# A change to a kernel

A Trainium2 kernel in Tile. Each change is traced through the code before it is run; then its result is given, and at the end why.

## The inputs

From the reference program:

~~~python
D_MODEL = 1024
BATCH = 1
SEQ = 512
DEPTH = 1
CTX_LEN = 256
GRID_W = 64
D_FOURIER = D_MODEL // 2
FOURIER_GROUPS = 4
FOURIER_GROUP_DIM = D_FOURIER // FOURIER_GROUPS
D_REC = D_MODEL - D_FOURIER
REC_HEADS = 4
REC_HEAD_DIM = D_REC // REC_HEADS
CHUNK = 64
SUB_CHUNK = 16
N_EXPERTS = 16
EC_CAPACITY_FACTOR = 2
D_EXPERT = 2816
NORM_EPS = 1e-6
D_IN = D_FOURIER + 5 * D_REC
N_ADA = 6
kernel_name = "hybrid_fnet_hgrn2_ec_moe_dit"
_drawn_inputs = setup_inputs
def setup_inputs(seed: int = 0) -> dict:
    key = jax.random.key(seed)
    ks = jax.random.split(key, 20)
    nrm = lambda k, shape, s: jax.random.normal(k, shape, jnp.float32) * s
    D = D_MODEL
    return {
        "x": nrm(ks[0], (BATCH, SEQ, D), 1.0),
        "c": nrm(ks[1], (BATCH, D), 1.0),
        "ctx": nrm(ks[2], (BATCH, CTX_LEN, D), 1.0),
        "c_ctx": nrm(ks[3], (D,), 1.0),
        "w_ada": nrm(ks[4], (DEPTH, D, N_ADA * D), 0.5 * D ** -0.5),
        "b_ada": nrm(ks[5], (DEPTH, N_ADA * D), 0.01),
        "g_mix": 1.0 + nrm(ks[6], (DEPTH, D), 0.02),
        "w_in": nrm(ks[7], (DEPTH, D, D_IN), D ** -0.5),
        "w_fourier": nrm(ks[8], (DEPTH, FOURIER_GROUPS, FOURIER_GROUP_DIM, FOURIER_GROUP_DIM), FOURIER_GROUP_DIM ** -0.5),
        "lb_logits": nrm(ks[9], (DEPTH + 1, 2, D_REC), 0.5),
        "g_rec": 1.0 + nrm(ks[10], (DEPTH, D_REC), 0.02),
        "w_out": nrm(ks[11], (DEPTH, D, D), D ** -0.5),
        "g_ffn": 1.0 + nrm(ks[12], (DEPTH, D), 0.02),
        "w_router": nrm(ks[13], (DEPTH, D, N_EXPERTS), D ** -0.5),
        "w_exp_gate": nrm(ks[14], (DEPTH, N_EXPERTS, D, D_EXPERT), D ** -0.5),
        "w_exp_up": nrm(ks[15], (DEPTH, N_EXPERTS, D, D_EXPERT), D ** -0.5),
        "w_exp_down": nrm(ks[16], (DEPTH, N_EXPERTS, D_EXPERT, D), D_EXPERT ** -0.5),
        "g_final": 1.0 + nrm(ks[17], (D,), 0.02),
    }
def setup_inputs(seed=0):
    import zlib
    import numpy as np
    out = dict(_drawn_inputs(seed))
    spreads = {}
    factors = {'ctx': 8.0,
     'c_ctx': 8.0,
     'b_ada': 5.599,
     'g_mix': 8.0,
     'lb_logits': 8.0,
     'g_rec': 8.0,
     'g_ffn': 8.0,
     'g_final': 2.871}
    for name, (base, spread) in spreads.items():
        noise = np.random.default_rng([zlib.crc32(name.encode()), seed]).standard_normal(out[name].shape)
        drawn = base * np.exp(spread * noise) if base else spread * noise
        out[name] = __import__('jax').numpy.asarray(drawn.astype(out[name].dtype))
    for name, factor in factors.items():
        out[name] = (out[name] * factor).astype(out[name].dtype)
    return out
~~~

## The kernel

This version passes the check below. Parts that the changes do not touch are left out, as marked.

~~~python
from contextlib import ExitStack
import numpy as np
import concourse.bass as bass
from concourse import mybir
from concourse._compat import with_exitstack
from concourse.masks import make_identity
F32 = mybir.dt.float32
F32R = mybir.dt.float32r
BF16 = mybir.dt.bfloat16
I32 = mybir.dt.int32
AF = mybir.ActivationFunctionType
ALU = mybir.AluOpType
AX = mybir.AxisListType
PSUM = bass.MemoryType.PSUM
P = 128
S = 512
CT = 256
D = 1024
NK = D // P
NH = 4
NE = 16
CAP = 64
DE = 2816
HALF = DE // 2
EPS = 1e-6
NROW = HALF // P
NSLOT_L = 7
NSLOT_R = 4
LAG = 6
FILL = 1.5
FILL1 = 2.5
C_COND = 0
C_BADA = 16
C_GMIX = 64
C_GFFN = 72
C_GREC = 80
C_LB = 84
C_WR = 100
C_WF = 228
C_SMALL = 740
K_CC = 0
K_SC = 128
K_MASK = 256
K_IOTA = 448
K_TRI = 512
K_ALL = 640
NPOS = S // 2 + 1
NEV = S // 4 + 1
def raw(ap, offset, dims):
    return bass.AP(ap.tensor, ap.offset + offset, [list(ap.ap[0])] + [list(d) for d in dims])
@with_exitstack
def hybrid_kernel(ctx: ExitStack, tc, x, ctxt, small, const, pos, w_ada, b_ada, w_in, w_out,
                  wg, wu, wd, g_final, out):
    nc = tc.nc
    nv, ns, ng, nt = nc.vector, nc.scalar, nc.gpsimd, nc.tensor
    ALL = slice(None)
    front = ExitStack()
    front.enter_context(tc.manual_schedule(engines={mybir.EngineType.PE}))
    ps = ctx.enter_context(tc.tile_pool(name="ps", bufs=1, space=PSUM))
    NB = {"acc": 4, "c": 2, "m": 1, "z": 1}
    def bank(tag, name):
        return ps.tile([P, 512], F32, tag=tag, bufs=NB[tag], name=name)
    pz = ctx.enter_context(tc.tile_pool(name="pz", bufs=1, side="left"))
    pk = tc.alloc_tile_pool(name="pk", bufs=1, side="left")
    p1b = tc.alloc_tile_pool(name="p1b", bufs=1, side="left")
    wst = tc.alloc_tile_pool(name="wst", bufs=1, side="right")
    hl = tc.alloc_tile_pool(name="hl", bufs=1, side="right")
    pc = tc.alloc_tile_pool(name="pc", bufs=1, side="left")
    sm = pz.tile([P, C_SMALL], F32, name="sm")
    ns.dma_start(sm, small)
    cst = pz.tile([P, K_ALL], F32, name="cst")
    ns.dma_start(cst, const)
    ident = pz.tile([P, P], F32, name="ident")
    make_identity(nc, ident)
    ones = pz.tile([P, 8], F32, name="ones")
    ng.memset(ones, 1.0)
    mhalf = pz.tile([P, 8], F32, name="mhalf")
    ng.memset(mhalf, -0.5)
    gt2b = pz.tile([P, 512], F32, name="gt2b")
    mask = cst[:, K_MASK:K_MASK + 192].rearrange("p (l t) -> p l t", l=6).bitcast(I32)
    one = ones[:, 0:1]
    def rms_scale(r_out, ss, n, width):
        nv.tensor_scalar(r_out, ss, 1.0 / width, EPS, op0=ALU.mult, op1=ALU.add)
        ng.tensor_tensor(r_out, r_out, mhalf[:, :n], op=ALU.pow)
    xlat = pk.tile([P, 4, D], F32, tag="rows", name="xlat")
    xctx = p1b.tile([P, 2, D], F32, tag="u", name="xctx")
    RB, SB = 4, 4
    def raw_tile(name):
        return wst.tile([P, 2, 512], F32, tag="raw", bufs=RB, name=name)
    def load_seg(col, kk, name):
        w = raw_tile(name)
        nc.sync.dma_start(w, w_in[kk * 256:(kk + 1) * 256, col:col + 512]
                          .rearrange("(a p) f -> p a f", p=P))
        return w
    def split_tile(w, name, low=None):
        wh = wst.tile([P, 2, 512], F32R, tag="wh", bufs=SB, name=f"{name}h")
        wl = wst.tile([P, 2, 512], F32R, tag="wl", bufs=SB, name=f"{name}l")
        ns.copy(wh, w)
        (low or nv).tensor_tensor(wl, w, wh.bitcast(F32), op=ALU.subtract)
        return wh, wl
    def mm3(o, a, b, start, stop):
        nt.matmul(o, lhsT=a[0], rhs=b[0], start=start, stop=False)
        nt.matmul(o, lhsT=a[1], rhs=b[0], start=False, stop=False)
        nt.matmul(o, lhsT=a[0], rhs=b[1], start=False, stop=stop)
    def pick(pair, sl):
        return (pair[0][sl], pair[1][sl])
    for i in range(4):
        nc.sync.dma_start(xlat[:, i, :], x[i * P:(i + 1) * P])
    cs = pz.tile([P, NK, 32], F32, name="cs")
    ng.memset(cs, 0.0)
    cond = sm[:, C_COND:C_COND + 16].rearrange("p (k r) -> p k r", r=2)
    csig = pz.tile([P, NK, 2], F32, name="csig")
# ... lines 113 to 115 left out
    def ada_mm(acc, k, j, w, n):
        nt.matmul(acc[32 * j:32 * j + 32, :n], lhsT=cs[:, k, :], rhs=w,
                  start=(k == 0), stop=(k == NK - 1), tile_position=(0, 32 * j))
    a1 = pz.tile([P, 2, NK], F32, name="a1")
    sh1 = pz.tile([P, 2, NK], F32, name="sh1")
    def ada_first(hf):
        acc = bank("z", f"adaA{hf}")
        hs = slice(hf * 4, hf * 4 + 4)
        for k in range(NK):
            w = wst.tile([P, 2, 512], F32, tag="wh" if k % 2 else "wl", bufs=SB, name=f"adaw{hf}_{k}")
# ... lines 126 to 129 left out
        row = pc.tile([P, 256], F32, tag="gcc", bufs=2, name=f"adar{hf}")
        nv.tensor_copy(row, acc[:, :256])
        tp = bank("m", f"adaT{hf}")
# ... lines 133 to 140 left out
        t = pc.tile([P, 2, 4], F32, tag="adat", bufs=2, name=f"adat{hf}")
# ... lines 142 to 145 left out
    fq = p1b.tile([P, NH, 3, S], F32, tag="fq", name="xT_")
    xT = fq.rearrange("p h a s -> p (h a s)").rearrange("p (k n) -> p k n", n=S + CT)
    ssq = pz.tile([P, 6], F32, name="ssq")
    rr = pz.tile([P, 6], F32, name="rr")
    def norm_rows(i, rows):
        junk = p1b.tile([P, D], F32, tag="gg", name=f"junk{i}")
        ns.activation(junk, rows, AF.Square, accum_out=ssq[:, i:i + 1])
        rms_scale(rr[:, i:i + 1], ssq[:, i:i + 1], 1, D)
        nv.tensor_scalar(rows, rows, rr[:, i:i + 1], None, op0=ALU.mult)
# ... lines 155 to 157 left out
        tp = bank("acc", f"xTp{k}")
# ... lines 159 to 164 left out
    hlat = (hl.tile([P, NK, S], F32R, name="hlat_h"), hl.tile([P, NK, S], F32R, name="hlat_l"))
    hctx = (pc.tile([P, NK, CT], F32R, name="hctx_h"), pc.tile([P, NK, CT], F32R, name="hctx_l"))
    def modulate(dst, k, r):
        src = xT[:, k, :S] if r == 0 else xT[:, k, S:]
        nv.tensor_scalar(src, src, a1[:, r, k:k + 1], sh1[:, r, k:k + 1], op0=ALU.mult, op1=ALU.add)
        ns.copy(dst[0][:, k, :], src)
        nv.tensor_tensor(dst[1][:, k, :], src, dst[0][:, k, :].bitcast(F32), op=ALU.subtract)
    lbl = sm[:, C_LB:C_LB + 16].rearrange("p (l q) -> p l q", l=2)
    lb = pz.tile([P, 2, NH], F32, name="lb")
    omlb = pz.tile([P, 2, NH], F32, name="omlb")
    lbt = pz.tile([P, 2, 8], F32, name="lbt")
    lbm = pz.tile([P, 8], F32, name="lbm")
# ... lines 177 to 184 left out
        def __init__(self, name, col, rows, with_ctx, low=None):
            self.name, self.col, self.rows, self.with_ctx = name, col, rows, with_ctx
            self.al, self.low = None, low
            self.loaded = {}
        def load(self, kk):
            self.loaded[kk] = load_seg(self.col, kk, f"{self.name}{kk}r")
        def units(self, kk):
            if kk not in self.loaded:
                self.load(kk)
            if self.al is None:
                self.al = [bank("acc", f"{self.name}_l{i}") for i in range(4)]
                self.ac = [bank("c", f"{self.name}_c{i}") for i in range(2)] if self.with_ctx else []
            w2 = split_tile(self.loaded.pop(kk), f"{self.name}{kk}", self.low)
            for a in range(2):
                k = 2 * kk + a
                st, sp = k == 0, k == NK - 1
                w = pick(w2, (ALL, a))
                for i in range(4):
                    cb = slice(i * P, (i + 1) * P)
                    if self.rows:
                        mm3(self.al[i], pick(hlat, (ALL, k, cb)), w, st, sp)
                    else:
                        mm3(self.al[i], pick(w, (ALL, cb)), pick(hlat, (ALL, k)), st, sp)
                    yield
                if self.with_ctx and self.rows:
                    for i in range(2):
                        mm3(self.ac[i], pick(hctx, (ALL, k, slice(i * P, (i + 1) * P))), w, st, sp)
                        yield
                elif self.with_ctx:
                    for i in range(4):
                        cb = slice(i * P, (i + 1) * P)
                        mm3(self.ac[i // 2][:, (i % 2) * CT:(i % 2 + 1) * CT],
                            pick(w, (ALL, cb)), pick(hctx, (ALL, k)),
                            st and i % 2 == 0, sp and i % 2 == 1)
                        if i % 2:
                            yield
        def step(self, kk):
            for _ in self.units(kk):
                pass
    class AdaGroup:
        def __init__(self, g):
            self.g, self.acc = g, None
        def step(self, k):
            g = self.g
            if self.acc is None:
                self.acc = bank("z", f"ada{g}")
            w = (adabuf[0][:, 0:2], adabuf[0][:, 2:4], adabuf[1])[k % 3]
            nc.sync.dma_start(w, w_ada[k * P:(k + 1) * P, g * 2048:(g + 1) * 2048]
                              .rearrange("p (a d) -> p a d", a=2))
            for j in range(4):
                ada_mm(self.acc, k, j, w[:, j // 2, (j % 2) * 512:(j % 2 + 1) * 512], 512)
        def finish(self):
            g = self.g
            brow = pc.tile([P, 512], F32, tag="gcc", bufs=2, name=f"brow{g}")
# ... lines 239 to 242 left out
            row = pc.tile([P, 512], F32, tag="gcc", bufs=2, name=f"adag{g}")
# ... lines 244 to 273 left out
        tp = bank("c", f"xTc{k}")
# ... lines 275 to 282 left out
    fq = p1b.tile([P, NH, 3, S], F32, tag="fq", name="fq")
# ... lines 284 to 286 left out
    v_lat = [p1b.tile([P, 512], F32, name=f"v{i}") for i in range(4)]
    s0 = p1b.tile([P, 2, NH, P], F32, name="s0")
    v_ctx = [pc.tile([P, 512], F32, name=f"vc{i}") for i in range(2)]
    fctx = [pc.tile([P, NH, CT], F32, name=f"fctx{d}") for d in range(2)]
    def gates_ctx(d, seg):
        for b in range(2):
            hs = slice(2 * b, 2 * b + 2)
            ns.activation(fctx[d][:, hs, :], seg.ac[b].rearrange("p (h n) -> p h n", h=2), AF.Sigmoid)
            for i in (2 * b, 2 * b + 1):
                nv.tensor_scalar(fctx[d][:, i, :], fctx[d][:, i, :], omlb[:, d, i:i + 1],
                                 lb[:, d, i:i + 1], op0=ALU.mult, op1=ALU.add)
    def gates_lat(d, seg, i):
        ns.activation(fq[:, i, d, :], seg.al[i], AF.Sigmoid)
        nv.tensor_scalar(fq[:, i, d, :], fq[:, i, d, :], omlb[:, d, i:i + 1], lb[:, d, i:i + 1],
                         op0=ALU.mult, op1=ALU.add)
    zero = pc.tile([P, CT], F32, name="zero")
    ng.memset(zero, 0.0)
    def ctx_states(d):
        gs = []
        for b in range(2):
            g = pc.tile([P, 2, CT], F32, tag="gcc", bufs=2, name=f"gcc{d}_{b}")
# ... lines 308 to 315 left out
        for b in range(2):
# ... lines 317 to 320 left out
            kt = pc.tile([P, 4, P], F32, tag="kct", name=f"kct{d}_{b}")
# ... lines 322 to 329 left out
            ns.activation(s0[:, d, 2 * b:2 * b + 2, :], so[:, :2 * P].rearrange("p (a e) -> p a e", a=2),
                          AF.Copy, scale=-1.0)
            yield
    adabuf = (pk.tile([P, 4, D], F32, tag="rows", name="adabuf0"),
              p1b.tile([P, 2, D], F32, tag="gg", name="adabuf1"))
# ... lines 335 to 339 left out
    for i in range(4):
        ns.copy(v_lat[i], sv.al[i])
    for i in range(2):
        ns.copy(v_ctx[i], sv.ac[i])
    gt1b = pk.tile([P, D], F32, tag="gt1", name="gt1b")
    arow1, atp = ag1.finish()
    sh2 = pz.tile([P, NK], F32, name="sh2")
    nv.tensor_copy(sh2.rearrange("p (j i) -> p j i", j=2), atp[:, 2:4, :])
    for j in range(2):
        src = arow1[32 * j:32 * j + 1, :]
        ns.dma_start(gt1b[:, j * 512:(j + 1) * 512],
                     bass.AP(src.tensor, src.offset, [list(src.ap[0]), [0, P], [1, 512]]))
    for kk in range(4):
        sff.step(kk)
# ... lines 354 to 359 left out
    a2 = pz.tile([P, NK], F32, name="a2")
    nv.scalar_tensor_tensor(a2.rearrange("p (j i) -> p j i", j=2), atp[:, 0:2, :], 1.0,
                            sm[:, C_GFFN:C_GFFN + 8].rearrange("p (j i) -> p j i", j=2),
                            op0=ALU.add, op1=ALU.mult)
    for j in range(2):
        src = arow2[64 + 32 * j:65 + 32 * j, :]
        ns.dma_start(gt2b[64 * j:64 * j + 64, :],
                     bass.AP(src.tensor, src.offset, [list(src.ap[0]), [0, 64], [1, 512]]))
    cst0 = ctx_states(0)
    next(cst0)
    for kk in range(4):
        for n, _ in enumerate(sfb.units(kk)):
            if kk > 0 and n % 8 == 4:
                next(cst0, None)
    for _ in cst0:
        pass
# ... lines 376 to 380 left out
    class Filler:
        def __init__(self):
            self.q = []
        def add(self, name, gen):
            self.q.append((name, gen))
        def take(self, n):
            while n > 0 and self.q:
                try:
                    next(self.q[0][1])
                    n -= 1
                except StopIteration:
                    self.q.pop(0)
        def until(self, name):
            while any(nm == name for nm, _ in self.q):
                self.take(1)
    fill = Filler()
    def seg_units(seg):
        for kk in range(4):
            yield from seg.units(kk)
    def g_units():
        yield from seg_units(sg)
        for i in range(NH):
            ns.activation(gg[:, i, :], sg.al[i], AF.Sigmoid)
            nv.scalar_tensor_tensor(gg[:, i, :], sg.al[i], sm[:, C_GREC + i:C_GREC + i + 1], gg[:, i, :],
                                    op0=ALU.mult, op1=ALU.mult)
    gg = p1b.tile([P, NH, S], F32, tag="gg", name="gg")
    fill.add("g", g_units())
    for _ in ctx_states(1):
        fill.take(3)
    pc.release()
    ph = tc.alloc_tile_pool(name="ph", bufs=1, side="left")
    mr = pk.tile([P, 2, NH, S], F32R, tag="rows", name="mr")
    mrh = [mr[:, 0, h, :] for h in range(NH)]
    mrl = [mr[:, 1, h, :] for h in range(NH)]
    HEADS = {}
    def head_scores(h):
        f, q = fq[:, h, 0:2, :], fq[:, h, 2, :]
        X = ph.tile([P, 4, S], F32, tag="X", bufs=2, name=f"X{h}")
        ns.activation(X[:, 0, :], f[:, 0, :], AF.Identity, bias=one, scale=-1.0)
        ns.activation(X[:, 3, :], f[:, 1, :], AF.Identity, bias=one, scale=-1.0)
        ks = ph.tile([P, S], F32, tag="ks", bufs=2, name=f"ks{h}")
        ng.tensor_tensor(ks, X[:, 0, :], X[:, 3, :], op=ALU.add)
        nv.tensor_tensor(X[:, 1, :], f[:, 1, :], q, op=ALU.mult)
        nv.tensor_tensor(X[:, 2, :], f[:, 0, :], q, op=ALU.mult)
        T = f
        at = ph.tile([P, 4, P], F32, tag="at", bufs=2, name=f"at{h}")
        dg = ph.tile([P, 4, 32], F32, tag="dg", bufs=2, name=f"dg{h}")
        def quads(l, kf, qf):
            b = bank("c", f"sc{h}_{l}")
            for c in range(4):
                for qd in range(4):
                    t0 = c * P + qd * 32
                    nt.matmul(b[32 * qd:32 * qd + 32, 32 * c:32 * c + 32],
                              lhsT=kf(t0), rhs=qf(t0), start=True, stop=True,
                              tile_position=(0, 32 * qd))
            sc = b[:, :P].rearrange("p (c t) -> p c t", c=4)
            if l == 1:
                ns.copy(dg, sc)
            else:
                nv.copy_predicated(dg, mask[:, l][:, None, :].to_broadcast([P, 4, 32]), sc)
        B = 1
        l = 1
        while B < P:
            if B <= 16:
                nb = 16 // B
                km = ph.tile([P, S], F32, tag="km", bufs=2, name=f"km{h}_{B}")
                for g in range(2):
                    ns.copy(km.rearrange("p (n g b) -> p n g b", g=2, b=B)[:, :, g, :],
                            X[:, 3 * g, :].rearrange("p (n g b) -> p n g b", g=2, b=B)[:, :, g, :])
                if B == 4:
                    quads(0, lambda t0: ks[:, t0:t0 + 32], lambda t0: q[:, t0:t0 + 32])
                quads(l, lambda t0: km[:, t0:t0 + 32],
                      lambda t0: raw(X[:], S + t0, [[2 * B, nb], [S + B, 2], [1, B]]))
                l += 1
                if B == 16:
                    for qd in range(4):
                        qs = slice(32 * qd, 32 * qd + 32)
                        ng.tensor_copy(at[qs, :, 32 * qd:32 * qd + 32], dg[qs])
            else:
                b = bank("c", f"sc{h}_b{B}")
                ng_ = P // B
                for c in range(4):
                    for qd in range(ng_):
                        t0 = c * P + qd * B
                        tq = c * P + (qd ^ 1) * B
                        ksl, qsl = (0, 2) if qd % 2 == 0 else (3, 1)
                        nt.matmul(b[B * qd:B * qd + B, B * c:B * c + B],
                                  lhsT=X[:, ksl, t0:t0 + B], rhs=X[:, qsl, tq:tq + B],
                                  start=True, stop=True, tile_position=(0, B * qd))
                for qd in range(ng_):
                    qs = slice(B * qd, B * qd + B)
                    o = B * (qd ^ 1)
                    ns.copy(at[qs, :, o:o + B], b[qs, :4 * B].rearrange("p (c t) -> p c t", c=4))
            n = S // (2 * B)
            XA = X[:, 0:2, :].rearrange("p s (n g b) -> p s n g b", g=2, b=B)[:, :, :, 0, :]
            XB = X[:, 2:4, :].rearrange("p s (n g b) -> p s n g b", g=2, b=B)[:, :, :, 1, :]
            Tv = T.rearrange("p s (n g) -> p s n g", g=2)
            nv.tensor_tensor(XA, XA, Tv[:, :, :, 1:2].to_broadcast([P, 2, n, B]), op=ALU.mult)
            nv.tensor_tensor(XB, XB, Tv[:, :, :, 0:1].to_broadcast([P, 2, n, B]), op=ALU.mult)
            T2 = ph.tile([P, 2, n], F32, tag=f"T{2 * B}", bufs=1 if B == 1 else 2, name=f"T{h}_{2 * B}")
            (ng if n > 32 else nv).tensor_tensor(T2, Tv[:, :, :, 0], Tv[:, :, :, 1], op=ALU.mult)
            T = T2
            B *= 2
            yield
        HEADS[h] = (X, T, at)
    def head_out(h):
        X, T, at = HEADS.pop(h)
        hc = slice(h * P, (h + 1) * P)
        st = ph.tile([P, 2, 3, P], F32, tag="st", name=f"st{h}")
        order = ((0, 1, 2), (3, 2, 1))
        kts = []
        for d in range(2):
            tp = bank("mz"[d], f"ktp{h}_{d}")
            for i, c in enumerate(order[d]):
                nt.transpose(tp[:, i * P:(i + 1) * P], X[:, 3 * d, c * P:(c + 1) * P], ident)
            kt = ph.tile([P, 3, P], F32, tag="kt", bufs=2, name=f"kt{h}_{d}")
            ns.copy(kt.rearrange("p a b -> p (a b)"), tp[:, :384])
            kts.append(kt)
        yield
        for d in range(2):
            dp = bank("mz"[d], f"dS{h}_{d}")
            for i, c in enumerate(order[d]):
                nt.matmul(dp[:, i * P:(i + 1) * P], lhsT=kts[d][:, i, :], rhs=v_lat[c][:, hc],
                          start=True, stop=True)
            for i, c in enumerate(order[d]):
                prev = s0[:, d, h, :] if i == 0 else st[:, d, i - 1, :]
                nv.scalar_tensor_tensor(st[:, d, i, :], prev, T[:, d, c:c + 1],
                                        dp[:, i * P:(i + 1) * P], op0=ALU.mult, op1=ALU.add)
        yield
        op = bank("m", f"o{h}")
        for c in range(4):
            oc = op[:, c * P:(c + 1) * P]
            tk = slice(c * P, (c + 1) * P)
            sf = s0[:, 0, h, :] if c == 0 else st[:, 0, c - 1, :]
            sb = s0[:, 1, h, :] if c == 3 else st[:, 1, 2 - c, :]
            nt.matmul(oc, lhsT=at[:, c, :], rhs=v_lat[c][:, hc], start=True, stop=False)
            nt.matmul(oc, lhsT=X[:, 2, tk], rhs=sf, start=False, stop=False)
            nt.matmul(oc, lhsT=X[:, 1, tk], rhs=sb, start=False, stop=True)
        y = ph.tile([P, 4, P], F32, tag="y", name=f"y{h}")
        ss = ph.tile([P, 4], F32, tag="oss", name=f"oss{h}")
        rh = ph.tile([P, 4], F32, tag="orr", name=f"orr{h}")
        for c in range(4):
            ns.activation(y[:, c, :], op[:, c * P:(c + 1) * P], AF.Square, accum_out=ss[:, c:c + 1])
        rms_scale(rh, ss, 4, P)
        for c in range(4):
            ns.activation(y[:, c, :], op[:, c * P:(c + 1) * P], AF.Copy, scale=rh[:, c:c + 1])
        yield
        yield
        fill.until("g")
        yt = bank("z", f"yT{h}")
        for c in range(4):
            nt.transpose(yt[:, c * P:(c + 1) * P], y[:, c, :], ident)
        tmp = ph.tile([P, S], F32, tag="ks", bufs=2, name=f"ytmp{h}")
        nv.tensor_tensor(tmp, yt, gg[:, h, :], op=ALU.mult)
        ns.copy(mrh[h], tmp)
        (nv if h == NH - 1 else ng).tensor_tensor(mrl[h], tmp, mrh[h].bitcast(F32), op=ALU.subtract)
        yield
    FT = {}
    def fourier():
        yield from seg_units(su)
        u_sb = p1b.tile([P, NH, S], F32, tag="u", name="u_sb")
        for i in range(4):
            ns.copy(u_sb[:, i, :], su.al[i])
        hl.release()
        FT["pm"] = pm = tc.alloc_tile_pool(name="pm", bufs=1, side="right")
        FT["mf"] = mf = pm.tile([P, 2, 4, S], F32R, name="mf")
        FT["pt"] = pt = tc.alloc_tile_pool(name="pt", bufs=1, side="right")
        ptab = pt.tile([P, 2, 2, NPOS], F32, name="ptab")
        nc.sync.dma_start(ptab, pos.rearrange("p (a b n) -> p a b n", a=2, b=2))
        ab = pt.tile([P, 2, 512], F32, name="ab")
        H = S // 2
        for a in range(2):
            pb = bank("acc", f"abp{a}")
            nt.matmul(pb, lhsT=cst[:, K_CC + a * P:K_CC + (a + 1) * P], rhs=sm[:, C_WF:C_WF + 512],
                      start=True, stop=True)
            ns.copy(ab[:, a, :], pb)
            yield
        def one(g):
            gc = slice(g * P, (g + 1) * P)
            fd = pt.tile([P, 2, H], F32, tag="fd", name=f"fd{g}")
            be = pt.tile([P, 2], F32, tag="be", bufs=2, name=f"be{g}")
            ng.memset(fd[:, :, 0:1], 0.0)
            nv.tensor_tensor(fd[:, 0, 1:], u_sb[:, g, 1:H], u_sb[:, g, S - 1:H:-1], op=ALU.add)
            nv.tensor_tensor(fd[:, 1, 1:], u_sb[:, g, 1:H], u_sb[:, g, S - 1:H:-1], op=ALU.subtract)
            ng.tensor_tensor(be[:, 0:1], u_sb[:, g, 0:1], u_sb[:, g, H:H + 1], op=ALU.add)
            ng.tensor_tensor(be[:, 1:2], u_sb[:, g, 0:1], u_sb[:, g, H:H + 1], op=ALU.subtract)
            yield
            tp = bank("acc", f"fdT{g}")
            for a in range(2):
                for b in range(2):
                    nt.transpose(tp[:, (2 * a + b) * P:(2 * a + b + 1) * P], fd[:, a, b * P:(b + 1) * P], ident)
            ft = pt.tile([P, 4, P], F32, tag="fdt", name=f"fdt{g}")
            ns.copy(ft.rearrange("p a b -> p (a b)"), tp)
            yield
            r = pt.tile([P, 2, NPOS], F32, tag="pq", name=f"pq{g}")
            for a in range(2):
                pp = bank("acc", f"fp{g}_{a}")
                for m in range(2):
                    nt.matmul(pp[:, :NPOS], lhsT=ft[:, 2 * a + m, :], rhs=ptab[:, a, m, :],
                              start=(m == 0), stop=(m == 1))
                if a == 0:
                    ns.activation(r[:, 0, :NEV], pp[:, :NEV], AF.Identity, bias=be[:, 0:1])
                    ns.activation(r[:, 0, NEV:], pp[:, NEV:NPOS], AF.Identity, bias=be[:, 1:2])
                else:
                    ns.copy(r[:, 1, :], pp[:, :NPOS])
            yield
            o = []
            for a in range(2):
                pp = bank("acc", f"fo{g}_{a}")
                nt.matmul(pp[:, :NPOS], lhsT=ab[:, a, gc], rhs=r[:, a, :], start=True, stop=True)
                o.append(pp)
            bs = pt.tile([P, NPOS], F32, tag="bs", name=f"bs{g}")
            ns.copy(bs, o[1][:, :NPOS])
            tmp = pt.tile([P, S], F32, tag="ft", name=f"ft{g}")
            nv.tensor_tensor(tmp[:, 0:H + 1:2], o[0][:, :NEV], bs[:, :NEV], op=ALU.subtract)
            nv.tensor_tensor(tmp[:, 1:H:2], o[0][:, NEV:NPOS], bs[:, NEV:NPOS], op=ALU.subtract)
            nv.tensor_tensor(tmp[:, S - 2:H:-2], o[0][:, 1:NEV - 1], bs[:, 1:NEV - 1], op=ALU.add)
            nv.tensor_tensor(tmp[:, S - 1:H:-2], o[0][:, NEV:NPOS], bs[:, NEV:NPOS], op=ALU.add)
            ns.copy(mf[:, 0, g, :], tmp)
            nv.tensor_tensor(mf[:, 1, g, :], tmp, mf[:, 0, g, :].bitcast(F32), op=ALU.subtract)
            yield
        for g in range(4):
            yield from one(g)
    def chain(*gens):
        for g in gens:
            yield from g
    fill.add("u", fourier())
    streams = [chain(head_scores(0), head_out(0), head_scores(2), head_out(2)),
               chain(head_scores(1), head_out(1), head_scores(3), head_out(3))]
    turn = 0
    quota = 0.0
    while streams:
        for i in range(len(streams) if turn >= LAG or len(streams) == 1 else 1):
            if i < len(streams):
                try:
                    next(streams[i])
                except StopIteration:
                    streams[i] = None
                quota += FILL if len(streams) == 2 and turn >= LAG else FILL1
                n = int(quota)
                quota -= n
                fill.take(n)
        streams = [g for g in streams if g is not None]
        turn += 1
    fill.until("u")
    pm, pt, mf = FT["pm"], FT["pt"], FT["mf"]
    pt.release()
    ph.release()
    p1b.release()
    px = tc.alloc_tile_pool(name="px", bufs=1, side="left", reuse_waits="tile")
    acc_x = px.tile([P, 4, D], F32, name="acc_x")
    wl_pool = tc.alloc_tile_pool(name="wl", bufs=1, side="left", reuse_waits="tile")
    mix = [(mf[:, 0, g, :], mf[:, 1, g, :]) for g in range(4)] + [(mrh[h], mrl[h]) for h in range(NH)]
    def load_out(k):
        w = raw_tile(f"wo{k}r")
        nc.sync.dma_start(w.rearrange("p a f -> p (a f)"), w_out[k * P:(k + 1) * P, :])
        wf = w.rearrange("p a f -> p (a f)")
        nv.tensor_tensor(wf, wf, gt1b, op=ALU.mult)
        return split_tile(w, f"wo{k}")
    oacc = [[bank("acc", f"op{i}_{hf}") for hf in range(2)] for i in range(2)]
    oacc.append([bank("c", f"op2_{hf}") for hf in range(2)])
    oacc.append([bank("z", "op3_0"), bank("m", "op3_1")])
    def out_mm(i, k, w, hfs=(0, 1)):
        for hf in hfs:
            mm3(oacc[i][hf], pick(mix[k], (ALL, slice(i * P, (i + 1) * P))), pick(w, (ALL, hf)),
                k == 0, k == NK - 1)
    for k in range(4):
# ... lines 648 to 654 left out
    w2 = pz.tile([P, NK, NE], F32, name="w2")
    nv.tensor_tensor(w2, wr, a2[:, :, None].to_broadcast([P, NK, NE]), op=ALU.mult)
    aff = pz.tile([P, 4, NE], F32, name="aff")
    posm = pz.tile([P, 4, NE], F32, name="posm")
    rr2 = pz.tile([P, 4], F32, name="rr2")
    ss2 = pz.tile([P, 4], F32, name="ss2")
    mx = pz.tile([P, 4], F32, name="mx")
    sme = pz.tile([P, 4], F32, name="sme")
    b16 = pz.tile([P, NE], F32, name="b16")
    tri = pz.tile([P, 2, P], BF16, name="tri")
    nv.tensor_copy(tri[:, 0, :], cst[:, K_TRI:K_TRI + P])
    ng.memset(tri[:, 1, :], 1.0)
    pq = tc.alloc_tile_pool(name="pq", bufs=1, side="right")
    sh2r = pq.tile([P, NK, P], F32, tag="x2t", bufs=2, name="sh2r")
    ng.tensor_copy(sh2r, sh2[:, :, None].to_broadcast([P, NK, P]))
    work = pq.tile([NE, S], F32, name="work")
    junk2 = pq.tile([P, D], F32, name="junk2")
    ssh = pq.tile([P, 4, 2], F32, name="ssh")
    x2ts = {}
    def finish(i, hf):
        for k in range(4, NK):
            out_mm(i, k, wlast[k - 4], (hf,))
        hs = slice(hf * 512, (hf + 1) * 512)
        nv.tensor_tensor(acc_x[:, i, hs], oacc[i][hf], acc_x[:, i, hs], op=ALU.add)
        ns.activation(junk2[:, hs], acc_x[:, i, hs], AF.Square, accum_out=ssh[:, i, hf:hf + 1])
    def turn_rows(i, hf):
        if hf == 0:
            x2ts[i] = pq.tile([P, NK, P], F32, tag="x2t", bufs=2, name=f"x2t{i}")
        tp = bank("acc", f"x2tp{i}_{hf}")
        for a in range(4):
            k = 4 * hf + a
            nt.transpose(tp[:, a * P:(a + 1) * P], acc_x[:, i, k * P:(k + 1) * P], ident)
        (ns.copy if hf else nv.tensor_copy)(x2ts[i][:, 4 * hf:4 * hf + 4].rearrange("p a n -> p (a n)"), tp)
    def logits(i):
        r = rr2[:, i:i + 1]
        nv.tensor_scalar(r, ssh[:, i, 0:1], ssh[:, i, 1:2], 1.0 / D, op0=ALU.add, op1=ALU.mult)
        nv.tensor_scalar(r, r, EPS, None, op0=ALU.add)
        ng.tensor_tensor(r, r, mhalf[:, :1], op=ALU.pow)
        lp = bank("acc", f"lp{i}")
        for k in range(NK):
            nt.matmul(lp[:, :NE], lhsT=x2ts[i][:, k, :], rhs=w2[:, k, :], start=(k == 0), stop=(k == NK - 1))
        af = aff[:, i, :]
        nv.scalar_tensor_tensor(af, lp[:, :NE], r, b16, op0=ALU.mult, op1=ALU.add)
        nv.tensor_reduce(mx[:, i:i + 1], af, axis=AX.X, op=ALU.max, negate=True)
        ns.activation(af, af, AF.Exp, bias=mx[:, i:i + 1], accum_out=sme[:, i:i + 1])
        nv.reciprocal(sme[:, i:i + 1], sme[:, i:i + 1])
        nv.tensor_scalar(af, af, sme[:, i:i + 1], None, op0=ALU.mult)
    def aff_rows(i):
        tp = bank("acc", f"affT{i}")
        nt.transpose(tp[:NE, :P], aff[:, i, :], ident)
        nv.tensor_copy(work[:, i * P:(i + 1) * P], tp[:NE, :P])
# ... lines 706 to 728 left out
    xn = pk.tile([P, 4, D], F32, tag="rows", name="xn")
    for i in range(4):
        nv.tensor_scalar(xn[:, i, :], acc_x[:, i, :], rr2[:, i:i + 1], None, op0=ALU.mult)
    m8 = pz.tile([NE, 8], F32, name="m8")
    for _ in range(CAP // 8):
        nv.max(m8, work)
        nv.match_replace(work, m8, work, -1.0)
    tp = bank("m", "selT")
    for i in range(4):
        nt.transpose(tp[:, i * NE:(i + 1) * NE], work[:, i * P:(i + 1) * P], ident[:NE, :NE])
    sel = pz.tile([P, 4, NE], BF16, name="sel")
# ... lines 740 to 750 left out
    pe = tc.alloc_tile_pool(name="pe", bufs=1, side="right", reuse_waits="tile")
    front.close()
    iota = cst[:, K_IOTA:K_IOTA + CAP]
    gfin = pk.tile([P, D], F32, tag="gt1", name="gfin")
    nslot = NSLOT_L + NSLOT_R
    cnt = [0]
    def slot(src, name, parts=1):
        i = cnt[0] % nslot
        cnt[0] += 1
        pool = wl_pool if i < NSLOT_L else pe
        t = pool.tile([P, DE], F32, tag=f"w{i}", name=name)
        o = 0
        for n in ((DE,) if parts == 1 else (D, D, DE - 2 * D)):
            nc.sync.dma_start(t[:, o:o + n], src[:, o:o + n])
            o += n
        return t
    CH = ((0, 512), (512, 512), (1024, 384))
    def gather(xst, oh, e, k):
        if k % 4 == 0:
            gather.gp = bank("m", f"gp{e}_{k}")
        o = (k % 4) * P
        for i in range(4):
            nt.matmul(gather.gp[:, o:o + P], lhsT=xn[:, i, k * P:(k + 1) * P],
                      rhs=oh[:, i].rearrange("p a j -> p (a j)"), start=(i == 0), stop=(i == 3))
        ns.activation(xst[:, k].rearrange("p a j -> p (a j)"), gather.gp[:, o:o + P], AF.Identity,
                      bias=sh2[:, k:k + 1], scale=a2[:, k:k + 1])
    xst = None
    for e in range(NE):
        fresh = e % 2 == 0
        if fresh:
            oh = pe.tile([P, 4, 2, CAP], F32, tag="oh", name=f"oh{e}")
# ... lines 782 to 784 left out
            xst = pe.tile([P, NK, 2, CAP], F32, tag="xst", bufs=2, name=f"xst{e}")
# ... lines 786 to 788 left out
        def up(w, name, first=False):
            b = [bank("acc", f"{name}{e}_{i}") for i in range(3)]
            for k in range(NK):
                if first:
                    gather(xst, oh, e, k)
                t = slot(w[e, k * P:(k + 1) * P, :], f"{name}w{e}_{k}")
                for i, (c0, n) in enumerate(CH):
                    for hf in range(2):
                        nt.matmul(b[i][64 * hf:64 * hf + 64, :n], lhsT=xst[:, k, e % 2, :],
                                  rhs=t[:, hf * HALF + c0:hf * HALF + c0 + n],
                                  start=(k == 0), stop=(k == NK - 1), tile_position=(0, 64 * hf))
            return b
        hid = pe.tile([P, HALF], F32, tag="hid", name=f"hid{e}")
# ... lines 802 to 806 left out
        ohg = pe.tile([P, 4, 2, CAP], F32, tag="ohg", name=f"ohg{e}")
# ... lines 808 to 811 left out
        tp = bank("m", f"ohT{e}")
        for i in range(4):
            nt.transpose(tp[:, i * P:(i + 1) * P], ohg[:, i].rearrange("p a j -> p (a j)"), ident)
        oht = pe.tile([P, S], F32, tag="oht", bufs=2, name=f"oht{e}")
# ... lines 816 to 819 left out
        hidT = pe.tile([P, NROW, P], F32, tag="hidT", name=f"hidT{e}")
# ... lines 821 to 845 left out
        ye = pe.tile([P, 512], F32, tag="ye", name=f"ye{e}")
        nv.tensor_tensor(ye, db, gt2b, op=ALU.mult)
# ... lines 848 to 855 left out
    for i in range(4):
        ss = pe.tile([P, 1], F32, tag="fss", bufs=4, name=f"fss{i}")
# ... lines 858 to 868 left out
    ph = 2.0 * np.pi * ((m * n) % S) / S
# ... lines 870 to 887 left out
def kernel(**inputs):
# ... lines 889 to 913 left out
    for name, v in ins.items():
        v = np.ascontiguousarray(v)
        arrays[f"in_{name}_dram"] = v
        args.append(nc.dram_tensor(f"in_{name}_dram", v.shape, mybir.dt.from_np(v.dtype),
                                   kind="ExternalInput").ap())
    args.append(nc.dram_tensor("out_0_dram", (S, D), F32, kind="ExternalOutput").ap())
# ... lines 920 to 924 left out
~~~

## The check

Each version is built for the chip and then run in the instruction-level simulator with its race detector on. The run must end, and the outputs must be finite and agree with the reference within bounds. A version can fail by a data race, a semaphore race, a deadlock, NaN or inf, wrong values, a read of memory that it has not written, or a refusal by the build. The simulator fills memory that was never written with NaN and refuses most reads of bytes that still belong to an earlier tile. Tile gives a tile its slot at its first write; tiles of one tag take their slots in the order in which the code first writes them, while other ready work may be reordered; a deadlock over slots is found when the kernel is built. The race detector takes semaphore waits and drains, with what follows from them, as order. Queue order serves between TensorE's matmuls and transposes, except in the row-tile case below; on another engine it does not order a compute instruction's write after an earlier compute instruction's read, whatever the distance. It also counts as data races, when nothing orders them, two engines on one PSUM bank and 32-partition quadrant, reads included; two matmuls from different row tiles of one tiling mode into one bank and quadrant; and two Pool instructions in which different Q7 cores both read or both write the same 16 partitions, the cores being counted from each operand's start partition. A wait on an engine's compute instruction covers its earlier compute instructions. Most reads of SBUF or PSUM bytes last written under another tensor's name are refused, padding included.

## Change 1, to the kernel above

~~~diff
--- before.py
+++ after.py
@@ -54,8 +54,8 @@
     nc = tc.nc
     nv, ns, ng, nt = nc.vector, nc.scalar, nc.gpsimd, nc.tensor
     ALL = slice(None)
+    EN = mybir.EngineType
     front = ExitStack()
-    front.enter_context(tc.manual_schedule(engines={mybir.EngineType.PE}))
     ps = ctx.enter_context(tc.tile_pool(name="ps", bufs=1, space=PSUM))
     NB = {"acc": 4, "c": 2, "m": 1, "z": 1}
     def bank(tag, name):
@@ -381,24 +381,38 @@
     class Filler:
         def __init__(self):
             self.q = []
+            self.due = []
+            self.new = []
         def add(self, name, gen):
             self.q.append((name, gen))
+        def post(self, fn):
+            self.new.append(fn)
+        def flush(self):
+            for fn in self.due:
+                fn()
+            self.due, self.new = self.new, []
         def take(self, n):
             while n > 0 and self.q:
                 try:
                     next(self.q[0][1])
+                    self.flush()
                     n -= 1
                 except StopIteration:
                     self.q.pop(0)
+            if not self.q:
+                self.flush()
+                self.flush()
         def until(self, name):
             while any(nm == name for nm, _ in self.q):
                 self.take(1)
+    front.enter_context(tc.manual_schedule(engines={EN.PE, EN.DVE, EN.Activation, EN.Pool}))
     fill = Filler()
     def seg_units(seg):
         for kk in range(4):
             yield from seg.units(kk)
     def g_units():
         yield from seg_units(sg)
+        yield
         for i in range(NH):
             ns.activation(gg[:, i, :], sg.al[i], AF.Sigmoid)
             nv.scalar_tensor_tensor(gg[:, i, :], sg.al[i], sm[:, C_GREC + i:C_GREC + i + 1], gg[:, i, :],
@@ -433,53 +447,68 @@
                     nt.matmul(b[32 * qd:32 * qd + 32, 32 * c:32 * c + 32],
                               lhsT=kf(t0), rhs=qf(t0), start=True, stop=True,
                               tile_position=(0, 32 * qd))
-            sc = b[:, :P].rearrange("p (c t) -> p c t", c=4)
+            return b[:, :P].rearrange("p (c t) -> p c t", c=4)
+        def take_scores(l, sc):
             if l == 1:
                 ns.copy(dg, sc)
             else:
                 nv.copy_predicated(dg, mask[:, l][:, None, :].to_broadcast([P, 4, 32]), sc)
+        kms = {}
+        def merge(B, g):
+            if g == 0:
+                kms[B] = ph.tile([P, S], F32, tag="km", bufs=2, name=f"km{h}_{B}")
+            ns.copy(kms[B].rearrange("p (n g b) -> p n g b", g=2, b=B)[:, :, g, :],
+                    X[:, 3 * g, :].rearrange("p (n g b) -> p n g b", g=2, b=B)[:, :, g, :])
+        merge(1, 0)
+        merge(1, 1)
+        yield
         B = 1
         l = 1
         while B < P:
             if B <= 16:
                 nb = 16 // B
-                km = ph.tile([P, S], F32, tag="km", bufs=2, name=f"km{h}_{B}")
-                for g in range(2):
-                    ns.copy(km.rearrange("p (n g b) -> p n g b", g=2, b=B)[:, :, g, :],
-                            X[:, 3 * g, :].rearrange("p (n g b) -> p n g b", g=2, b=B)[:, :, g, :])
-                if B == 4:
-                    quads(0, lambda t0: ks[:, t0:t0 + 32], lambda t0: q[:, t0:t0 + 32])
-                quads(l, lambda t0: km[:, t0:t0 + 32],
-                      lambda t0: raw(X[:], S + t0, [[2 * B, nb], [S + B, 2], [1, B]]))
+                km = kms.pop(B)
+                sc = quads(l, lambda t0: km[:, t0:t0 + 32],
+                           lambda t0: raw(X[:], S + t0, [[2 * B, nb], [S + B, 2], [1, B]]))
+                sc0 = quads(0, lambda t0: ks[:, t0:t0 + 32], lambda t0: q[:, t0:t0 + 32]) if B == 4 else None
+            else:
+                sc = bank("c", f"sc{h}_b{B}")
+                nq = P // B
+                for c in range(4):
+                    for qd in range(nq):
+                        t0 = c * P + qd * B
+                        tq = c * P + (qd ^ 1) * B
+                        ksl, qsl = (0, 2) if qd % 2 == 0 else (3, 1)
+                        nt.matmul(sc[B * qd:B * qd + B, B * c:B * c + B],
+                                  lhsT=X[:, ksl, t0:t0 + B], rhs=X[:, qsl, tq:tq + B],
+                                  start=True, stop=True, tile_position=(0, B * qd))
+            n = S // (2 * B)
+            XA = X[:, 0:2, :].rearrange("p s (n g b) -> p s n g b", g=2, b=B)[:, :, :, 0, :]
+            XB = X[:, 2:4, :].rearrange("p s (n g b) -> p s n g b", g=2, b=B)[:, :, :, 1, :]
+            Tv = T.rearrange("p s (n g) -> p s n g", g=2)
+            nv.tensor_tensor(XA, XA, Tv[:, :, :, 1:2].to_broadcast([P, 2, n, B]), op=ALU.mult)
+            if B < 16:
+                merge(2 * B, 0)
+            nv.tensor_tensor(XB, XB, Tv[:, :, :, 0:1].to_broadcast([P, 2, n, B]), op=ALU.mult)
+            if B < 16:
+                merge(2 * B, 1)
+            T2 = ph.tile([P, 2, n], F32, tag=f"T{2 * B}", bufs=1 if B == 1 else 2, name=f"T{h}_{2 * B}")
+            (ng if n > 32 else nv).tensor_tensor(T2, Tv[:, :, :, 0], Tv[:, :, :, 1], op=ALU.mult)
+            T = T2
+            if B <= 16:
+                take_scores(l, sc)
+                if sc0 is not None:
+                    take_scores(0, sc0)
                 l += 1
                 if B == 16:
                     for qd in range(4):
                         qs = slice(32 * qd, 32 * qd + 32)
                         ng.tensor_copy(at[qs, :, 32 * qd:32 * qd + 32], dg[qs])
             else:
-                b = bank("c", f"sc{h}_b{B}")
-                ng_ = P // B
-                for c in range(4):
-                    for qd in range(ng_):
-                        t0 = c * P + qd * B
-                        tq = c * P + (qd ^ 1) * B
-                        ksl, qsl = (0, 2) if qd % 2 == 0 else (3, 1)
-                        nt.matmul(b[B * qd:B * qd + B, B * c:B * c + B],
-                                  lhsT=X[:, ksl, t0:t0 + B], rhs=X[:, qsl, tq:tq + B],
-                                  start=True, stop=True, tile_position=(0, B * qd))
-                for qd in range(ng_):
+                for qd in range(nq):
                     qs = slice(B * qd, B * qd + B)
                     o = B * (qd ^ 1)
-                    ns.copy(at[qs, :, o:o + B], b[qs, :4 * B].rearrange("p (c t) -> p c t", c=4))
-            n = S // (2 * B)
-            XA = X[:, 0:2, :].rearrange("p s (n g b) -> p s n g b", g=2, b=B)[:, :, :, 0, :]
-            XB = X[:, 2:4, :].rearrange("p s (n g b) -> p s n g b", g=2, b=B)[:, :, :, 1, :]
-            Tv = T.rearrange("p s (n g) -> p s n g", g=2)
-            nv.tensor_tensor(XA, XA, Tv[:, :, :, 1:2].to_broadcast([P, 2, n, B]), op=ALU.mult)
-            nv.tensor_tensor(XB, XB, Tv[:, :, :, 0:1].to_broadcast([P, 2, n, B]), op=ALU.mult)
-            T2 = ph.tile([P, 2, n], F32, tag=f"T{2 * B}", bufs=1 if B == 1 else 2, name=f"T{h}_{2 * B}")
-            (ng if n > 32 else nv).tensor_tensor(T2, Tv[:, :, :, 0], Tv[:, :, :, 1], op=ALU.mult)
-            T = T2
+                    ns.copy(at[qs, :, o:o + B], sc[qs, :4 * B].rearrange("p (c t) -> p c t", c=4))
             B *= 2
             yield
         HEADS[h] = (X, T, at)
@@ -516,20 +545,26 @@
             nt.matmul(oc, lhsT=at[:, c, :], rhs=v_lat[c][:, hc], start=True, stop=False)
             nt.matmul(oc, lhsT=X[:, 2, tk], rhs=sf, start=False, stop=False)
             nt.matmul(oc, lhsT=X[:, 1, tk], rhs=sb, start=False, stop=True)
+        TAILS.append(head_tail(h, op))
+        yield
+    TAILS = []
+    def head_tail(h, op):
         y = ph.tile([P, 4, P], F32, tag="y", name=f"y{h}")
         ss = ph.tile([P, 4], F32, tag="oss", name=f"oss{h}")
         rh = ph.tile([P, 4], F32, tag="orr", name=f"orr{h}")
+        yield
         for c in range(4):
             ns.activation(y[:, c, :], op[:, c * P:(c + 1) * P], AF.Square, accum_out=ss[:, c:c + 1])
         rms_scale(rh, ss, 4, P)
+        yield
         for c in range(4):
             ns.activation(y[:, c, :], op[:, c * P:(c + 1) * P], AF.Copy, scale=rh[:, c:c + 1])
         yield
-        yield
-        fill.until("g")
         yt = bank("z", f"yT{h}")
         for c in range(4):
             nt.transpose(yt[:, c * P:(c + 1) * P], y[:, c, :], ident)
+        yield
+        fill.until("g")
         tmp = ph.tile([P, S], F32, tag="ks", bufs=2, name=f"ytmp{h}")
         nv.tensor_tensor(tmp, yt, gg[:, h, :], op=ALU.mult)
         ns.copy(mrh[h], tmp)
@@ -538,6 +573,7 @@
     FT = {}
     def fourier():
         yield from seg_units(su)
+        yield
         u_sb = p1b.tile([P, NH, S], F32, tag="u", name="u_sb")
         for i in range(4):
             ns.copy(u_sb[:, i, :], su.al[i])
@@ -553,54 +589,64 @@
             pb = bank("acc", f"abp{a}")
             nt.matmul(pb, lhsT=cst[:, K_CC + a * P:K_CC + (a + 1) * P], rhs=sm[:, C_WF:C_WF + 512],
                       start=True, stop=True)
-            ns.copy(ab[:, a, :], pb)
+            fill.post(lambda a=a, pb=pb: ns.copy(ab[:, a, :], pb))
             yield
-        def one(g):
-            gc = slice(g * P, (g + 1) * P)
+        def fold(g):
             fd = pt.tile([P, 2, H], F32, tag="fd", name=f"fd{g}")
             be = pt.tile([P, 2], F32, tag="be", bufs=2, name=f"be{g}")
             ng.memset(fd[:, :, 0:1], 0.0)
-            nv.tensor_tensor(fd[:, 0, 1:], u_sb[:, g, 1:H], u_sb[:, g, S - 1:H:-1], op=ALU.add)
-            nv.tensor_tensor(fd[:, 1, 1:], u_sb[:, g, 1:H], u_sb[:, g, S - 1:H:-1], op=ALU.subtract)
+            ng.tensor_tensor(fd[:, 0, 1:], u_sb[:, g, 1:H], u_sb[:, g, S - 1:H:-1], op=ALU.add)
+            ng.tensor_tensor(fd[:, 1, 1:], u_sb[:, g, 1:H], u_sb[:, g, S - 1:H:-1], op=ALU.subtract)
             ng.tensor_tensor(be[:, 0:1], u_sb[:, g, 0:1], u_sb[:, g, H:H + 1], op=ALU.add)
             ng.tensor_tensor(be[:, 1:2], u_sb[:, g, 0:1], u_sb[:, g, H:H + 1], op=ALU.subtract)
-            yield
+            return fd, be
+        def one(g, fd, be):
+            gc = slice(g * P, (g + 1) * P)
             tp = bank("acc", f"fdT{g}")
             for a in range(2):
                 for b in range(2):
                     nt.transpose(tp[:, (2 * a + b) * P:(2 * a + b + 1) * P], fd[:, a, b * P:(b + 1) * P], ident)
             ft = pt.tile([P, 4, P], F32, tag="fdt", name=f"fdt{g}")
-            ns.copy(ft.rearrange("p a b -> p (a b)"), tp)
+            fill.post(lambda: ns.copy(ft.rearrange("p a b -> p (a b)"), tp))
+            yield
+            nxt.append(fold(g + 1) if g < 3 else None)
             yield
             r = pt.tile([P, 2, NPOS], F32, tag="pq", name=f"pq{g}")
+            def evict(a, pp):
+                if a == 0:
+                    ns.activation(r[:, 0, :NEV], pp[:, :NEV], AF.Identity, bias=be[:, 0:1])
+                    ns.activation(r[:, 0, NEV:], pp[:, NEV:NPOS], AF.Identity, bias=be[:, 1:2])
+                else:
+                    ns.copy(r[:, 1, :], pp[:, :NPOS])
             for a in range(2):
                 pp = bank("acc", f"fp{g}_{a}")
                 for m in range(2):
                     nt.matmul(pp[:, :NPOS], lhsT=ft[:, 2 * a + m, :], rhs=ptab[:, a, m, :],
                               start=(m == 0), stop=(m == 1))
-                if a == 0:
-                    ns.activation(r[:, 0, :NEV], pp[:, :NEV], AF.Identity, bias=be[:, 0:1])
-                    ns.activation(r[:, 0, NEV:], pp[:, NEV:NPOS], AF.Identity, bias=be[:, 1:2])
-                else:
-                    ns.copy(r[:, 1, :], pp[:, :NPOS])
+                fill.post(lambda a=a, pp=pp: evict(a, pp))
+                yield
             yield
             o = []
-            for a in range(2):
+            for a in (1, 0):
                 pp = bank("acc", f"fo{g}_{a}")
                 nt.matmul(pp[:, :NPOS], lhsT=ab[:, a, gc], rhs=r[:, a, :], start=True, stop=True)
                 o.append(pp)
-            bs = pt.tile([P, NPOS], F32, tag="bs", name=f"bs{g}")
-            ns.copy(bs, o[1][:, :NPOS])
-            tmp = pt.tile([P, S], F32, tag="ft", name=f"ft{g}")
-            nv.tensor_tensor(tmp[:, 0:H + 1:2], o[0][:, :NEV], bs[:, :NEV], op=ALU.subtract)
-            nv.tensor_tensor(tmp[:, 1:H:2], o[0][:, NEV:NPOS], bs[:, NEV:NPOS], op=ALU.subtract)
-            nv.tensor_tensor(tmp[:, S - 2:H:-2], o[0][:, 1:NEV - 1], bs[:, 1:NEV - 1], op=ALU.add)
-            nv.tensor_tensor(tmp[:, S - 1:H:-2], o[0][:, NEV:NPOS], bs[:, NEV:NPOS], op=ALU.add)
-            ns.copy(mf[:, 0, g, :], tmp)
-            nv.tensor_tensor(mf[:, 1, g, :], tmp, mf[:, 0, g, :].bitcast(F32), op=ALU.subtract)
+            def out_rows():
+                bs = pt.tile([P, NPOS], F32, tag="bs", name=f"bs{g}")
+                ns.copy(bs, o[0][:, :NPOS])
+                tmp = pt.tile([P, S], F32, tag="ft", name=f"ft{g}")
+                nv.tensor_tensor(tmp[:, 0:H + 1:2], o[1][:, :NEV], bs[:, :NEV], op=ALU.subtract)
+                nv.tensor_tensor(tmp[:, 1:H:2], o[1][:, NEV:NPOS], bs[:, NEV:NPOS], op=ALU.subtract)
+                nv.tensor_tensor(tmp[:, S - 2:H:-2], o[1][:, 1:NEV - 1], bs[:, 1:NEV - 1], op=ALU.add)
+                nv.tensor_tensor(tmp[:, S - 1:H:-2], o[1][:, NEV:NPOS], bs[:, NEV:NPOS], op=ALU.add)
+                ns.copy(mf[:, 0, g, :], tmp)
+                ng.tensor_tensor(mf[:, 1, g, :], tmp, mf[:, 0, g, :].bitcast(F32), op=ALU.subtract)
+            fill.post(out_rows)
             yield
+        nxt = [fold(0)]
+        yield
         for g in range(4):
-            yield from one(g)
+            yield from one(g, *nxt.pop(0))
     def chain(*gens):
         for g in gens:
             yield from g
@@ -609,21 +655,27 @@
                chain(head_scores(1), head_out(1), head_scores(3), head_out(3))]
     turn = 0
     quota = 0.0
-    while streams:
-        for i in range(len(streams) if turn >= LAG or len(streams) == 1 else 1):
-            if i < len(streams):
+    while streams or TAILS:
+        for i in range(2):
+            if i < len(streams) and (i == 0 or turn >= LAG):
                 try:
                     next(streams[i])
                 except StopIteration:
                     streams[i] = None
-                quota += FILL if len(streams) == 2 and turn >= LAG else FILL1
-                n = int(quota)
-                quota -= n
-                fill.take(n)
+            if i == 0:
+                for g in list(TAILS):
+                    if next(g, g) is g:
+                        TAILS.remove(g)
+            quota += FILL if turn >= LAG else FILL1
+            n = int(quota)
+            quota -= n
+            fill.take(n)
         streams = [g for g in streams if g is not None]
         turn += 1
     fill.until("u")
     pm, pt, mf = FT["pm"], FT["pt"], FT["mf"]
+    front.close()
+    front.enter_context(tc.manual_schedule(engines={EN.PE}))
     pt.release()
     ph.release()
     p1b.release()
@@ -635,7 +687,7 @@
         w = raw_tile(f"wo{k}r")
         nc.sync.dma_start(w.rearrange("p a f -> p (a f)"), w_out[k * P:(k + 1) * P, :])
         wf = w.rearrange("p a f -> p (a f)")
-        nv.tensor_tensor(wf, wf, gt1b, op=ALU.mult)
+        ng.tensor_tensor(wf, wf, gt1b, op=ALU.mult)
         return split_tile(w, f"wo{k}")
     oacc = [[bank("acc", f"op{i}_{hf}") for hf in range(2)] for i in range(2)]
     oacc.append([bank("c", f"op2_{hf}") for hf in range(2)])
~~~

### Trace

1. Hunks in order.
 - Early `manual_schedule` on PE is dropped; `EN` is added.
 - `Filler` gains `due`, `new`, `post`, `flush`. A manual schedule over PE, DVE, Activation and Pool starts here.
 - `g_units` gains a yield before its gating.
 - `head_scores`: `quads` returns its bank view, `take_scores` evicts it later, `merge` builds `km` (tag "km", 2 slots) one level ahead, and a setup yield is added.
 - `head_out` ends after the `op` matmuls (tag "m", 1 slot). Squares, copies, `yt` (tag "z", 1 slot) and `tmp` (tag "ks") move into `head_tail`, queued in `TAILS`.
 - `fourier`: evictions are posted, folds go to Pool, and `fo` is done in order 1, 0.
 - Main loop: tails advance at `i == 0`; `front` is closed and reopened with PE only.
 - `load_out` multiplies on Pool.

2. Does removing the early PE schedule alter data? The same instructions and tiles are emitted; Tile still tracks dependencies and may reorder ready PE work. `EN` is bound before its use. Nothing in the printed lines is left unordered.

3. When do posted functions run? `take` calls `next`, then `flush`, which runs `due` and moves `new` to `due`. A function posted in unit u therefore runs after unit u+1. The `ft` copy is posted with the fdT transposes and runs after the `fold(g + 1)` unit; the `fp` matmuls read `ft` one unit later. `evict(0)` runs after the a=1 unit, `evict(1)` after the blank unit, and `fo` follows. The two `ab` copies run after the a=1 unit and the `fold(0)` unit. The last `out_rows` is covered by `if not self.q:` with its two flushes. Each write precedes its read.

4. Do the four "acc" slots suffice in `fourier`? The sequence per group is fdT, fp0, fp1, fo1, fo0. The next fdT takes fp0's slot, already evicted. Then `out_rows` runs, before the next group's later banks need the fo slots. The order of `o` also fits: `o[0]` is a=1 and feeds `bs`, `o[1]` is a=0.

5. Does `km` hold? `merge(1, ...)` is in setup. At B=1, 2, 4, 8 the next `km` is built after the matching half of X is updated, and `kms.pop(B)` serves B=1 to 16. With two streams, each holds one live `km`; a step's `quads` finishes reading the old one before `merge(2 * B, 0)` writes a new one. At B=4 both "c" banks are taken within the step and evicted at its end, and l=1 to 5 with l=0 are all covered. `sc0` is read only under B <= 16, where it is set.

6. Units per head. `head_scores` now has one setup unit and seven levels: 8 yields. `head_out` yields after `kts`, after dS and after `TAILS.append`: 3. Each head takes 11 steps.
 - Stream 0 steps once per turn from turn 0. Head 0: setup 0, levels 1 to 7, ktp 8, dS 9, op 10. Head 2: setup 11, levels 12 to 18, ktp 19.
 - Stream 1 starts at turn 6 because of `turn >= LAG` with LAG = 6. Head 1: setup 6, levels 7 to 13, ktp 14, dS 15, op 16. Head 3 starts at 17.

7. Tail 0. It is appended in turn 10 at i=0, so the loop that follows in the same pass advances it: tiles at 10, Squares at 11, Copies at 12, `yt` transposes at 13, multiply at 14. Head 1's ktp in turn 14 is emitted at i=1, after the tail's multiply. It needs "m" (op0, last read in turn 12) and "z" (yt0, last read earlier in turn 14). Both reads precede it in code, so this trip closes.

8. "ks" slots: ks0, ks1, ks2 (turn 11), ytmp0 (turn 14). ks1 is last read at head 1's B=4, turn 9, so ytmp0 has room. ks3 at turn 17 finds ks2 (last read turn 14) or ytmp0 done. This place is in order.

9. Tail 1. `TAILS.append(head_tail(h, op))` for head 1 happens in turn 16 at i=1, after that turn's tail pass. Its steps are thus one turn later relative to its head: tiles at 17, Squares at 18, Copies at 19, `yt` at 20. At turn 19, what comes first? The loop runs `next(streams[i])` for i=0 and only then `for g in list(TAILS):`. Stream 0's step in turn 19 is head 2's first `head_out` unit:
 - `tp = bank("mz"[d], f"ktp{h}_{d}")` with d=0, tag "m", `NB["m"]` = 1;
 - PE transposes into it;
 - `ns.copy(kt.rearrange("p a b -> p (a b)"), tp[:, :384])` on Activation.
 After that, tail 1 emits `ns.activation(y[:, c, :], op[:, c * P:(c + 1) * P], AF.Copy, ...)`, four reads of op1, which lies in the only "m" slot.

10. Who waits for whom? The transposes into ktp2_0 need the "m" slot, which op1 gives up only after all its accessors, the turn 19 Copies included. Activation is in the manual set, so its instructions stay in code order: the kt copy of head 2 stands ahead of those Copies. The kt copy waits for the transposes, the transposes for op1's release, and the release for Copies queued behind the kt copy. The manual schedule fixes Activation's order, so nothing on it can overtake. That is a closed cycle.

11. Can anything break it? `fill.take(n)` advances only the filler, not `TAILS`; `fill.until("g")` is called from a tail's later unit. Nothing steps a tail between op1 in turn 16 and stream 0's step in turn 19 except the passes of turns 17 and 18, which reach tiles and Squares. The quota has no effect on turn numbers. The `streams` list still has both entries, since head 3 is running. So the order is fixed by the code, not by timing.

12. Remaining places. Pool folds and the `mf` low part use SBUF operands only, and Pool can reach those. `ng.tensor_tensor(wf, wf, gt1b, ...)` is SBUF as well. The loop ends only when `TAILS` is empty, so `ph.release()` comes after the last tail. Reusing `front` after `close` is ordinary for an ExitStack.

13. Weighing: the arithmetic, the posted evictions and most slots come out right. The single "m" bank at turn 19 is the one place where a new tile is written in code before an in-order engine has emitted the old tile's last read. The cycle holds on every schedule that keeps Activation in code order, and slot deadlocks are found when the kernel is built. The expected end is a deadlock over the "m" slot, between op1 and ktp2_0, before any value is computed.

Verdict before the run: it deadlocks (chance of passing: 5 in 100).

### Result

The version deadlocked.

~~~text
DeadlockException: Deadlock detected!
Tile wo4h_2991 (needed by I-2993, InstTensorCopy from kernel.py::98) is waiting for a slot of tag 'wh' of pool 'wst' (bufs=4); all of that tag's slots are held by wo0h_2866, wo1h_2897, wo2h_2929, wo3h_2960.
Tile ktp2_0_2498 (needed by I-2499, InstMatmult from kernel.py::524) is waiting for a slot of tag 'm' of pool 'ps' (bufs=1); all of that tag's slots are held by o1_2349.
If the tiles on a line above must be live at the same time, raise bufs= for their tag or give some of them another tag.
  line 972, in kernel: with _tile.TileContext(nc) as tc:
~~~

## Trying a fix

Steps 9 and 10 found it: `ktp2_0_2498` wants the single "m" slot that `o1_2349` holds. `wo4h_2991`, behind `wo0h` to `wo3h`, is the consequence of blocked TensorE. A repair must emit op1's Copies before turn 19 yet keep `yt1` after turn 20's `dS2_1`.

~~~diff
--- before.py
+++ after.py
@@ -553,5 +553,4 @@
         ss = ph.tile([P, 4], F32, tag="oss", name=f"oss{h}")
         rh = ph.tile([P, 4], F32, tag="orr", name=f"orr{h}")
-        yield
         for c in range(4):
             ns.activation(y[:, c, :], op[:, c * P:(c + 1) * P], AF.Square, accum_out=ss[:, c:c + 1])
@@ -560,4 +559,5 @@
         for c in range(4):
             ns.activation(y[:, c, :], op[:, c * P:(c + 1) * P], AF.Copy, scale=rh[:, c:c + 1])
+        yield
         yield
         yt = bank("z", f"yT{h}")
~~~

Tail 1 now runs Squares at 17, Copies at 18, `yt` at 20 after `dS2_1`, and the multiply at 21, so op1 is free before turn 19. Tail 0 still multiplies in turn 14 before head 1's ktp. In turn 25 ktp3_1 precedes tail 2's multiply, but that multiply depends on nothing behind ktp3_1, so "z" is freed. The risk left is a Pool race or an order in unprinted lines that the deadlock hid. Chance of passing: 77 in 100.

The patched version passed the check.

The patched version passed, which confirms the cure of the "m" cycle; it was not run on a chip. No order beyond need is added: Squares and Copies lose one turn of distance from op's matmuls. "must emit op1's Copies before turn 19" is too strong: turn 19 ahead of stream 0's step would also serve. "keep `yt1` after turn 20's `dS2_1`" is too strong as well: for "z" it is enough that yt1's multiply is not queued on DVE behind the reads of `dS2_1`, so a `yt1` at turn 18 with its multiply at turn 19 would close no cycle there. The `wo4h` reading guesses at left-out lines. ktp3_1 at turn 25 needs no mending.

## Why change 1 failed

The rule comes from the code: "m" has one slot, and `manual_schedule` with `EN.PE` and `EN.Activation` keeps those engines in code order, so on Activation a tile's last read must not stand behind a read of the tile that takes its slot. In the passing kernel the Squares and Copies followed the op matmuls in one unit, and only PE was manual.

On a chip. The build stops while the instructions are being ordered, so no program exists and nothing reaches a chip.

The trace in hindsight. The forecast of a deadlock was right, and by the true cause. Steps 9 and 10 decided it, on step 6's turn numbers; recounted, 8 plus 3 yields, o1 in turn 16 and ktp2 in turn 19 all hold.

Step 13 is false where it calls the "m" bank at turn 19 "the one place" where a new tile precedes the old tile's last read. Stream 0 ends in turn 22, so head 3 steps at i=0 from turn 23, and in turn 25 ktp3_1 (tag "z") is emitted before tail 2's multiply reads yt2. No cycle closes there, since that read is on DVE, with nothing ahead of it needing ktp3_1. The patched version keeps this order and passed.

The message settles the doubt over "m". No verdict step rested on left-out lines.

To carry over. When a change splits a tile's last reads into a later generator and adds their engine to a manual schedule, list by turn each first write of a tile against the last read of the tile whose slot it takes, for every stream and its offset; tags with one slot are the tightest. A reader queued behind a consumer of the new tile on the same in-order engine closes a slot cycle.
